# A change to a kernel

A Trainium2 kernel in Tile for eight cores. Each change is traced through the code before it is run; then its result is given, and at the end why.

## The inputs

From the reference program:

~~~python
D_MODEL = 1024
BATCH = 1
SEQ = 256
DEPTH = 1
GRID_W = 64
RET_HEADS = 4
RET_DK = 64
RET_DV = 64
NAT_HEADS = 4
NAT_DIM = 64
NAT_KH = 8
NAT_KW = 16
HGRN_HEADS = 4
HGRN_DK = 64
HGRN_DV = 64
DIFF_HEADS = 4
DIFF_DQK = 64
DIFF_DV = 128
N_BRANCH = 4
CHUNK = 64
Q_BLOCK = 128
N_EXPERTS = 64
TOP_K = 8
N_GROUPS = 8
TOPK_GROUPS = 4
EXPERT_HIDDEN = 256
SHARED_HIDDEN = 256
ROUTED_SCALE = 2.5
MOE_BLOCK = 128
EPS = 1e-5
MASK_VALUE = -1e30
ALPHA = (2.0 * DEPTH) ** 0.25
BETA = (8.0 * DEPTH) ** -0.25
RET_QK = RET_HEADS * RET_DK
RET_V = RET_HEADS * RET_DV
NAT_W = NAT_HEADS * NAT_DIM
HGRN_K = HGRN_HEADS * HGRN_DK
HGRN_V = HGRN_HEADS * HGRN_DV
DIFF_QK = DIFF_HEADS * 2 * DIFF_DQK
DIFF_V = DIFF_HEADS * DIFF_DV
SPLITS = (RET_QK, RET_QK, RET_V, RET_V,
          NAT_W, NAT_W, NAT_W,
          HGRN_K, HGRN_K, HGRN_K, HGRN_V, HGRN_V,
          DIFF_QK, DIFF_QK, DIFF_V)
IN_WIDTH = sum(SPLITS)
kernel_name = 'hybrid_gated_encoder_block'
def setup_float32(seed: int = 0) -> dict:
    key = jax.random.key(0)
    ks = iter(jax.random.split(key, 32))
    nrm = lambda shape, scale: scale * jax.random.normal(next(ks), shape, jnp.float32)
    L, D = DEPTH, D_MODEL
    return {
        'x': nrm((BATCH, SEQ, D), 1.0),
        'ln_in_g': 1.0 + nrm((D,), 0.02),
        'ln_in_b': nrm((D,), 0.02),
        'w_in': nrm((L, D, IN_WIDTH), D ** -0.5),
        'w_gate': nrm((L, D, N_BRANCH * D), D ** -0.5),
        'b_gate': nrm((L, N_BRANCH * D), 0.1),
        'w_br_ret': nrm((L, RET_V, D), RET_V ** -0.5),
        'w_br_nat': nrm((L, NAT_W, D), NAT_W ** -0.5),
        'w_br_hgrn': nrm((L, HGRN_V, D), HGRN_V ** -0.5),
        'w_br_diff': nrm((L, DIFF_V, D), DIFF_V ** -0.5),
        'w_out': nrm((L, D, D), BETA * D ** -0.5),
        'ret_gn': 1.0 + nrm((L, RET_HEADS, RET_DV), 0.02),
        'nat_rpb': nrm((L, NAT_HEADS, 2 * NAT_KH - 1, 2 * NAT_KW - 1), 0.1),
        'hgrn_lb': nrm((L, 2, HGRN_K), 1.0),
        'hgrn_gn': 1.0 + nrm((L, HGRN_HEADS, HGRN_DV), 0.02),
        'diff_lambda': nrm((L, 4, DIFF_DQK), 0.1),
        'diff_subln': 1.0 + nrm((L, DIFF_HEADS, DIFF_DV), 0.02),
        'ln1_g': 1.0 + nrm((L, D), 0.02),
        'ln1_b': nrm((L, D), 0.02),
        'w_router': nrm((L, D, N_EXPERTS), D ** -0.5),
        'router_bias': nrm((L, N_EXPERTS), 0.01),
        'w_e_gate': nrm((L, N_EXPERTS, D, EXPERT_HIDDEN), D ** -0.5),
        'w_e_up': nrm((L, N_EXPERTS, D, EXPERT_HIDDEN), D ** -0.5),
        'w_e_down': nrm((L, N_EXPERTS, EXPERT_HIDDEN, D), BETA * EXPERT_HIDDEN ** -0.5),
        'w_s_gate': nrm((L, D, SHARED_HIDDEN), D ** -0.5),
        'w_s_up': nrm((L, D, SHARED_HIDDEN), D ** -0.5),
        'w_s_down': nrm((L, SHARED_HIDDEN, D), BETA * SHARED_HIDDEN ** -0.5),
        'ln2_g': 1.0 + nrm((L, D), 0.02),
        'ln2_b': nrm((L, D), 0.02),
    }
def setup_float32(seed=0):
    import zlib
    import numpy as np
    out = dict(_drawn_inputs(seed))
    spreads = {}
    factors = {'ret_gn': 3.95,
     'nat_rpb': 3.574,
     'hgrn_gn': 4.619,
     'diff_subln': 3.894,
     'ln2_g': 3.112,
     'ln2_b': 2.739}
    for name, (base, spread) in spreads.items():
        noise = np.random.default_rng([zlib.crc32(name.encode()), seed]).standard_normal(out[name].shape)
        drawn = base * np.exp(spread * noise) if base else spread * noise
        out[name] = jnp.asarray(drawn.astype(out[name].dtype))
    for name, factor in factors.items():
        out[name] = (out[name] * factor).astype(out[name].dtype)
    return out
def setup_inputs():
    return {k: jnp.asarray(v).astype(jnp.bfloat16) for k, v in setup_float32(0).items()}
~~~

## The kernel

This version passes the check below. Parts that the changes do not touch are left out, as marked.

~~~python
import math
from contextlib import ExitStack
import concourse.bass as bass
from concourse import mybir
BF = mybir.dt.bfloat16
F32 = mybir.dt.float32
F16 = mybir.dt.float16
I32 = mybir.dt.int32
U16 = mybir.dt.uint16
AF = mybir.ActivationFunctionType
OP = mybir.AluOpType
AXX = mybir.AxisListType.X
G8 = [list(range(8))]
AX = ("core_a", "core_b", "hbm")
EPS = 1e-5
ALPHA = 2.0 ** 0.25
SL = 64
NB = 256 // SL - 1
NL = 6
SLOTS = [(0, 1024, 64), (256, 1280, 64), (2048, 3072, 128), (2304, 3136, 128), (768, 3584, 128),
         (2816, 3648, 128), (512, 1536, 64), (2560, 4096, 128), (1792, 4160, 128)]
def input_shard_spec():
    e = (None, AX, None, None)
    return {
        "w_e_gate": e, "w_e_up": e, "w_e_down": e,
        "w_br_ret": (None, None, AX), "w_br_nat": (None, None, AX),
        "w_br_hgrn": (None, None, AX), "w_br_diff": (None, None, AX),
        "w_out": (None, AX, None),
        "w_s_gate": (None, None, AX), "w_s_up": (None, None, AX), "w_s_down": (None, AX, None),
    }
def kernel(tc, ins, outs):
    with ExitStack() as st:
        _body(st, tc, ins, outs)
def _body(st, tc, ins, outs):
    nc = tc.nc
    V, A, PE, PL, SP = nc.vector, nc.scalar, nc.tensor, nc.gpsimd, nc.sync
    cp = st.enter_context(tc.sbuf_pool(name="cp", bufs=1))
    wk = st.enter_context(tc.sbuf_pool(name="wk", bufs=2))
    ps = st.enter_context(tc.psum_pool(name="ps", bufs=8))
    def T(shape, dt, name, tag=None):
        return cp.tile(shape, dt, name=name, tag=tag or name)
    def PS(name, dt=F32):
        return ps.tile([128, 512 if dt == F32 else 1024], dt, name=name, tag="ps")
# ... lines 44 to 49 left out
    warm = T([128, 256], F16, "warm")
    for i, v in enumerate((id16, idb)):
        PL.memset(v[:], 0.0)
        tc.keep_in_program_order(PL.affine_select(out=v[:], in_=v[:], pattern=[[1, 128]], compare_op=OP.not_equal, fill=1.0, base=0, channel_multiplier=-1))
# ... lines 54 to 59 left out
    A.dma_start(out=rows[0:8, :], in_=ins["ln_in_g"][:].rearrange("(k p) -> k p", p=128))
    A.dma_start(out=rows[8:16, :], in_=ins["ln_in_b"][:].rearrange("(k p) -> k p", p=128))
    xo = T([128, 256], BF, "xo")
    for t in range(2):
        A.dma_start(out=xo[t * 64:(t + 1) * 64, :], in_=ins["x"][0, bass.ds(pid * 16 + t * 128, 16), :].rearrange("pp (q j) -> q pp j", q=4))
# ... lines 65 to 69 left out
    def bulk(out, in_, depth=4):
        d = SP.dma_start(out=out, in_=in_)
        if len(chain) >= depth:
            tc.add_manual_dep(d.ins, chain[-depth].ins.name,
                              mybir.DependencyInfo(mybir.DependencyClass.Sync, mybir.DependencyReason.DATA),
                              reason="limit the transfers in flight")
        chain.append(d)
# ... lines 77 to 102 left out
    def load_expert(e):
        for hf in range(2):
            ks = slice(hf * 4, hf * 4 + 4)
            bulk(weg(e)[:, ks, :], ins["w_e_gate"][0, e].rearrange("(k p) n -> p k n", p=128)[:, ks, :])
            bulk(weu(e)[:, ks, :], ins["w_e_up"][0, e].rearrange("(k p) n -> p k n", p=128)[:, ks, :])
        for hf in range(2):
            bulk(wed(e)[:, hf, :], ins["w_e_down"][0, e].rearrange("(k p) n -> p k n", p=128)[:, hf, :])
# ... lines 110 to 114 left out
    V.memset(antf[:], 0.0)
    PL.affine_select(out=antf[:], in_=antf[:], pattern=[[1, 128]], compare_op=OP.not_equal, fill=1.0, base=-127, channel_multiplier=1)
    anti = T([128, 128], BF, "anti")
    V.memset(anti[:], 0.0)
    for hb in range(2):
        PL.affine_select(out=anti[:], in_=anti[:], pattern=[[1, 128]], compare_op=OP.not_equal, fill=1.0, base=-63 - 128 * hb, channel_multiplier=1)
    scr = wall[:, 5, :].bitcast(F32)
    dist = scr[:, 0:512].bitcast(I32)
    PL.iota(dist.rearrange("p (a b) -> p a b", a=2), [[-128, 2], [1, 256]], base=0, channel_multiplier=-1)
    jj = wk.tile([128, 64], I32, name="jj", bufs=1)
    ii = wk.tile([128, 64], I32, name="ii", bufs=1)
    PL.iota(jj[:], [[0, 64]], base=0, channel_multiplier=1)
    PL.iota(ii[:].rearrange("p (a b) -> p a b", a=2), [[0, 2], [1, 32]], base=0, channel_multiplier=0)
    cji = wk.tile([128, 64], I32, name="cji", bufs=1)
    PL.iota(cji[:], [[1, 64]], base=0, channel_multiplier=0)
    bsi = T([128, 129], I32, "bsi")
    PL.iota(bsi[:, 0:128].rearrange("p (a b c) -> p a b c", a=2, b=4), [[64, 2], [0, 4], [1, 16]], base=0, channel_multiplier=0)
    PL.iota(bsi[:, 128:129], [[0, 1]], base=0, channel_multiplier=1)
    one16 = T([128, 128], F16, "one16")
    V.memset(one16[:], 1.0)
    tri = T([128, 128], F16, "tri")
    PL.affine_select(out=tri[:], in_=one16[:], pattern=[[1, 128]], compare_op=OP.is_gt, fill=0.0, base=0, channel_multiplier=-1)
    ioi = T([128, NB + 1, SL], I32, "ioi")
    PL.iota(ioi[:].rearrange("p a s -> p (a s)"), [[1, (NB + 1) * SL]], base=-1000, channel_multiplier=0)
    PL.dma_start(out=rows[16:48, :], in_=ins["b_gate"][0].rearrange("(k p) -> k p", p=128))
    PL.dma_start(out=rows[48:52, :], in_=ins["diff_subln"][0])
    PL.dma_start(out=rows[52:56, 0:64], in_=ins["ret_gn"][0])
    PL.dma_start(out=rows[52:56, 64:128], in_=ins["hgrn_gn"][0])
    rpb = T([128, 2, 4, 64], BF, "rpb")
    for r in range(4):
# ... lines 145 to 147 left out
        src = _reap(src[:, a0:a0 + 64], [[1, 64], [31, 4], [1, 64]])
        PL.dma_start(out=rpb[64 * (r % 2):64 * (r % 2) + 64, r // 2, :, :], in_=src)
    lamb = T([128, 256], BF, "lamb")
    PL.dma_start(out=lamb[:], in_=ins["diff_lambda"][0].rearrange("a b -> (a b)").unsqueeze(0).to_broadcast([128, 256]))
    vecs = T([128, 6, 256], BF, "vecs")
    for i, n in enumerate(["ln_in_g", "ln_in_b", "ln1_g", "ln1_b", "ln2_g", "ln2_b"]):
        src = ins[n][:] if n.startswith("ln_in") else ins[n][0]
        for t in range(2):
            PL.dma_start(out=vecs[t * 64:(t + 1) * 64, i, :], in_=_reap(src, [[256, 4], [0, 16], [1, 256]]))
    rbb = T([128, 64], BF, "rbb")
    PL.dma_start(out=rbb[:], in_=ins["router_bias"][0:1, :].to_broadcast([128, 64]))
    def keep_warm(n):
        w = PS("w")
        for i in range(n):
            tc.keep_in_program_order(PE.matmul(w[:, 0:256], lhsT=warm[:, 0:128], rhs=warm[:], start=True, stop=True))
    st6 = T([128, 2, 2, 6], F32, "st6")
    mv = T([128, 2, 2], F32, "mv")
    lnv = T([128, 2], F32, "lnv")
    rstd = T([128, 2], F32, "rstd")
    xn = T([128, 2, 1024], F16, "xn", "rv")
    for t in range(2):
        for c in range(2):
            V.bn_stats(st6[:, t, c, :], x_sb[:, t, c * 512:(c + 1) * 512])
        V.bn_aggr(mv[:, t, :], st6[:, t, :, :].rearrange("p a b -> p (a b)"))
        A.activation(lnv[:, t:t + 1], mv[:, t, 1:2], AF.Ln, bias=epst[:])
        A.activation(rstd[:, t:t + 1], lnv[:, t:t + 1], AF.Exp, scale=-0.5)
        V.tensor_scalar(xn[:, t, :], x_sb[:, t, :], mv[:, t, 0:1], rstd[:, t:t + 1], op0=OP.subtract, op1=OP.mult)
    keep_warm(14)
    colp = PS("colp", BF)
    PE.transpose(colp[:, 0:16], rows[0:16, :], idb[0:16, 0:16])
    cols = T([128, 64], F32, "cols")
    V.tensor_copy(cols[:, 0:16], colp[:, 0:16])
    hT = T([128, 8, 256], F16, "hT", "hT")
    tps = [PS("tpv", F16), PS("tpa", F16), PS("tpw", F16)]
    where = {0: (0, 0), 1: (0, 1), 2: (0, 2), 3: (0, 3), 4: (2, 0), 5: (1, 0), 6: (1, 1), 7: (1, 2)}
    KO = (0, 5, 1, 2, 6, 3, 7, 4)
    for t in range(2):
        for k in KO:
            i, c = where[k]
            c0 = c * 256 + t * 128
            PE.transpose(tps[i][:, c0:c0 + 128], xn[:, t, k * 128:(k + 1) * 128], id16[:])
    for k in KO:
        i, c = where[k]
        i = tps[i][:, c * 256:c * 256 + 256]
        if k < 5:
            V.tensor_scalar(hT[:, k, :], i, cols[:, k:k + 1], cols[:, 8 + k:9 + k], op0=OP.mult, op1=OP.add)
        else:
            A.activation(hT[:, k, :], i, AF.Identity, bias=cols[:, 8 + k:9 + k], scale=cols[:, k:k + 1])
    ln8 = T([128, 1], F32, "ln8")
    V.memset(ln8[:], -math.log(8.0))
    hc4 = T([128, 4, 3], F32, "hc4")
# ... lines 199 to 204 left out
    hcol = T([128, 6], F32, "hcol")
    def head_cols():
        colp2 = PS("colp2", BF)
        PE.transpose(colp2[:, 0:64], rows[:], idb[0:64, 0:64])
        V.tensor_copy(cols[:, 16:64], colp2[:, 16:64])
        V.tensor_scalar(hcol[:, 0:1], cols[:, bass.ds(h + 48, 1)], 0.8, None, op0=OP.mult)
        V.tensor_copy(hcol[:, 1:2], cols[:, bass.ds(h + 52, 1)])
        for b in range(4):
            V.tensor_scalar(hcol[:, 2 + b:3 + b], cols[:, bass.ds(pid + (16 + b * 8), 1)], -1.0, None, op0=OP.mult)
    thr = T([128, NL - 1], F32, "thr")
    for lv in range(1, NL):
        V.memset(thr[:, lv - 1:lv], float(2 ** (lv - 1)))
    ybuf = T([128, 2, 256], F16, "ybuf")
    V.memset(ybuf[:], 0.0)
    onesq = T([128, 128], BF, "onesq")
    gate = T([128, 4, 256], F16, "gate")
    gps = [PS("gp0"), PS("gp1")]
    for g in gps:
        V.memset(g[:, 0:1], 0.0)
    def gate_mm(b, ks):
        for k in ks:
            tc.keep_in_program_order(PE.matmul(gps[b // 2][:, (b % 2) * 256:(b % 2 + 1) * 256], lhsT=wgt[:, k, b, :], rhs=hT[:, k, :],
                                               start=(k == 0), stop=(k == 7)))
    def gates(half):
        hb = slice(half * 2, half * 2 + 2)
        lg = scr[:, 2048:3072].rearrange("p (b n) -> p b n", b=4)
        for b in (half * 2, half * 2 + 1):
            A.activation(lg[:, b, :], gps[half][:, (b % 2) * 256:(b % 2 + 1) * 256], AF.Exp, bias=hcol[:, 2 + b:3 + b], scale=-1.0)
        A.activation(lg[:, hb, :], lg[:, hb, :], AF.Ln, bias=1.0)
        A.activation(gate[:, hb, :], lg[:, hb, :], AF.Exp, scale=-1.0)
    def rms_tail(oall, g_col, out, mult):
        osq = wk.tile([128, 256], BF, name="osq", bufs=1)
        A.activation(osq[:], oall, AF.Square)
        msp = PS("msp")
        PE.matmul(msp[:, 0:256], lhsT=onesq[:], rhs=osq[:], start=True, stop=True)
        rs = wk.tile([128, 256], F32, name="rs", bufs=1)
        if mult is not None:
            tt = wk.tile([128, 256], F32, name="tt", tag="sg2", bufs=1)
            V.scalar_tensor_tensor(tt[:], oall, g_col, mult, op0=OP.mult, op1=OP.mult)
        A.activation(rs[:], msp[:, 0:256], AF.Ln, bias=epst[:])
        A.activation(rs[:], rs[:], AF.Exp, scale=-0.5)
        if mult is None:
            V.scalar_tensor_tensor(out, oall, g_col, rs[:], op0=OP.mult, op1=OP.mult)
        else:
            V.tensor_tensor(out, tt[:], rs[:], op=OP.mult)
    def proj(out, s, n, rhs_of_k):
        for k in KO:
            PE.matmul(out, lhsT=wq[:, k, s:s + n, :].rearrange("p s n -> p (s n)"), rhs=rhs_of_k(k), start=(k == KO[0]), stop=(k == KO[-1]))
# ... lines 253 to 257 left out
    def own_norm(z, g, b, outs_, warm=0):
        s6 = wk.tile([128, 6], F32, name="s6")
        tc.keep_in_program_order(V.bn_stats(s6[:], z))
        m2 = wk.tile([128, 2], F32, name="m2")
        V.bn_aggr(m2[:], s6[:])
        V.scalar_tensor_tensor(m2[:, 1:2], m2[:, 0:1], m2[:, 0:1], m2[:, 1:2], op0=OP.mult, op1=OP.add)
        sp = PS("stp")
        PE.matmul(sp[:, 0:2], lhsT=bsel[:], rhs=m2[:], start=True, stop=True)
        keep_warm(warm)
        m3 = wk.tile([128, 2], F32, name="m3")
        V.tensor_copy(m3[:], sp[:, 0:2])
        rs1 = wk.tile([128, 1], F32, name="rs1")
        V.scalar_tensor_tensor(rs1[:], m3[:, 0:1], m3[:, 0:1], m3[:, 1:2], op0=OP.mult, op1=OP.subtract)
        zn = wk.tile([128, 256], F32, name="zn", tag="PQ6", bufs=1)
        A.activation(rs1[:], rs1[:], AF.Ln, bias=epst[:], scale=-1.0)
        V.scalar_tensor_tensor(zn[:], z, m3[:, 0:1], g, op0=OP.subtract, op1=OP.mult)
        A.activation(rs1[:], rs1[:], AF.Exp, scale=-0.5)
        for o in outs_:
            V.scalar_tensor_tensor(o, zn[:], rs1[:], b, op0=OP.mult, op1=OP.add)
    def split16(v, hl):
        V.tensor_copy(hl[0][:], v[:])
        V.tensor_tensor(hl[1][:], v[:], hl[0][:], op=OP.subtract)
    ah = T([128, 256], F32, "ah")
    ahl = [T([128, 256], F16, "ah_hi"), T([128, 256], F16, "ah_lo")]
    def own_in():
        own_norm(xo[:], vecs[:, 0, :], vecs[:, 1, :], [ah[:]], warm=12)
        V.tensor_scalar(ah[:], ah[:], ALPHA, None, op0=OP.mult)
        split16(ah, ahl)
    fwd = lambda k: hT[:, k, :]
    rev = lambda k: hT[:, k, ::-1]
    qk = T([64, 2, 256], F16, "qk")
    vt = T([128, 2, 192], F16, "vt")
    with tc.If(pid < 4) as arm:
        V.memset(onesq[:], 0.0)
        V.memset(onesq[0:64, 0:64], 1.0 / 64)
        V.memset(onesq[64:128, 64:128], 1.0 / 64)
        V.tensor_scalar(jj[:], jj[:], 31, None, op0=OP.bitwise_and)
        xr = wk.tile([128, 64], I32, name="xr", bufs=1)
        V.tensor_tensor(xr[:], ii[:], jj[:], op=OP.bitwise_xor)
        gt = wk.tile([128, 64], F32, name="gt", bufs=1)
        V.tensor_tensor(gt[:], ii[:], jj[:], op=OP.is_gt)
        xf = wk.tile([128, 64], F32, name="xf", bufs=1)
        V.tensor_copy(xf[:], xr[:])
        V.tensor_tensor(xf[:], xf[:], gt[:], op=OP.mult)
        lm = wk.tile([128, NL, 64], U16, name="lm", bufs=1)
        V.tensor_scalar(lm[:, 0, :], xr[:], 0.0, None, op0=OP.is_equal)
        V.tensor_tensor(lm[:, 1:NL, :], xf[:].unsqueeze(1).to_broadcast([128, NL - 1, 64]),
                        thr[:].unsqueeze(2).to_broadcast([128, NL - 1, 64]), op=OP.is_ge)
        dm = wall[:, 6, 4096:5120].bitcast(F32)
        dz = scr[:, 512:1024]
        V.tensor_scalar(dz, dist, hc[:, 1:2], None, op0=OP.mult)
        V.scalar_tensor_tensor(dm, dist, hc[:, 0:1], dz, op0=OP.mult, op1=OP.min)
        A.activation(dm, dm, AF.Exp, bias=ln8[:])
        V.tensor_scalar(dz, dist, 0.0, 0.125, op0=OP.is_equal, op1=OP.mult)
        V.tensor_tensor(dm, dm, dz, op=OP.add)
        fp = PS("fp")
        proj(fp[0:64, 0:256], 2, 1, fwd)
        proj(fp[64:128, 0:256], 3, 1, rev)
        proj(fp[0:64, 256:512], 8, 1, fwd)
        proj(fp[64:128, 256:512], 8, 1, rev)
        fe = wall[:, 6, 5120:6144].bitcast(F32)
        fh = (slice(0, 256), slice(256, 512))
        for c in fh:
            A.activation(fe[:, c], fp[:, c], AF.Exp, scale=-1.0)
        for c in fh:
            A.activation(fe[:, c], fe[:, c], AF.Ln, bias=1.0)
        for c in fh:
            A.activation(fe[:, c], fe[:, c], AF.Exp, scale=-1.0)
        uu = fe[:, 0:256]
        q0 = wk.tile([128, 256], F16, name="q0", bufs=1)
        PQ = [wk.tile([128, 2, 256], F16, name=f"PQ{i}", tag=f"PQ{i}", bufs=1) for i in range(8)]
        QL, PR = [p[:, 0, :] for p in PQ], [p[:, 1, :] for p in PQ]
        V.tensor_scalar(QL[0], uu, -1.0, 1.0, op0=OP.mult, op1=OP.add)
        V.tensor_tensor(q0[:], fp[:, 256:512], fe[:, 256:512], op=OP.mult)
        V.tensor_tensor(PR[0], q0[:], uu, op=OP.mult)
        rp = PS("rp")
        proj(rp[0:64, 0:256], 0, 1, fwd)
        proj(rp[0:64, 256:512], 1, 1, fwd)
        V.tensor_copy(qk[:].rearrange("p a b -> p (a b)"), rp[0:64, :])
        vp = PS("vp")
        for t in range(2):
            for k in range(8):
                PE.matmul(vp[:, t * 192:t * 192 + 128], lhsT=hT[:, k, t * 128:(t + 1) * 128],
                          rhs=wq[:, k, 6:8, :].rearrange("p s n -> p (s n)"), start=(k == 0), stop=(k == 7))
        A.copy(vt[:, :, 0:128], vp[:, 0:384].rearrange("p (a b) -> p a b", a=2)[:, :, 0:128])
        vr = PS("vr")
        for t in range(2):
            PE.matmul(vr[:, t * 64:t * 64 + 64], lhsT=antf[:], rhs=vt[:, 1 - t, 64:128], start=True, stop=True)
        A.copy(vt[:, :, 128:192], vr[:, 0:128].rearrange("p (a b) -> p a b", a=2))
        gp2 = PS("gp2")
        proj(gp2[:, 0:256], 4, 2, fwd)
        sg = wk.tile([128, 256], F32, name="sg", tag="sg", bufs=1)
        A.activation(sg[:], gp2[:, 0:256], AF.Exp, scale=-1.0)
        A.activation(sg[:], sg[:], AF.Ln, bias=1.0)
        A.activation(sg[:], sg[:], AF.Exp, scale=-1.0)
        V.tensor_tensor(sg[:], gp2[:, 0:256], sg[:], op=OP.mult)
        head_cols()
        S32 = [wk.tile([128, 2, 32], F16, name=f"S32{d}", bufs=1) for d in range(2)]
        S128 = [wk.tile([128, 2, 128], F16, name=f"S128{d}", bufs=1) for d in range(2)]
        SX = [wk.tile([128, 128], F16, name=f"SX{d}", bufs=1) for d in range(2)]
        for d in range(2):
            V.memset(S32[d][:], 0.0)
            V.memset(S128[d][:], 0.0)
        def small_level(lv, K, Q):
            for d in range(2):
                lp = PS(f"lp{d}")
                ln = slice(64 * d, 64 * d + 64)
                for t in range(2):
                    for b in range(4):
                        c0 = t * 128 + b * 32
                        PE.matmul(lp[32 * b:32 * b + 32, t * 32:(t + 1) * 32], lhsT=K[ln, c0:c0 + 32], rhs=Q[ln, c0:c0 + 32],
                                  start=True, stop=True, skip_group_check=True)
                V.copy_predicated(S32[d][:].rearrange("p a b -> p (a b)"), lm[:, lv, :], lp[:, 0:64])
        small_level(0, QL[0], q0[:])
        tot = uu
        for lv in range(8):
            B = 1 << lv
            K, Q = QL[lv], PR[lv]
            if lv < 5:
                small_level(lv + 1, K, Q)
            elif lv == 5:
                for d in range(2):
                    lp = PS(f"lp{d}")
                    ln = slice(64 * d, 64 * d + 64)
                    for t in range(2):
                        for m in range(2):
                            c0 = t * 128 + m * 64
                            PE.matmul(lp[64 * m:64 * m + 32, t * 32:(t + 1) * 32], lhsT=K[ln, c0:c0 + 32], rhs=Q[ln, c0 + 32:c0 + 64],
                                      start=True, stop=True, skip_group_check=True)
                    for m in range(2):
                        A.copy(S128[d][64 * m:64 * m + 32, :, 64 * m + 32:64 * m + 64],
                               lp[64 * m:64 * m + 32, 0:64].rearrange("p (t i) -> p t i", t=2))
            elif lv == 6:
                for d in range(2):
                    lp = PS(f"lp{d}")
                    ln = slice(64 * d, 64 * d + 64)
                    for t in range(2):
                        PE.matmul(lp[0:64, t * 64:(t + 1) * 64], lhsT=K[ln, t * 128:t * 128 + 64], rhs=Q[ln, t * 128 + 64:t * 128 + 128],
                                  start=True, stop=True, skip_group_check=True)
                    A.copy(S128[d][0:64, :, 64:128], lp[0:64, 0:128].rearrange("p (t i) -> p t i", t=2))
            else:
                for d in range(2):
                    lp = PS(f"lp{d}")
                    ln = slice(64 * d, 64 * d + 64)
                    PE.matmul(lp[:, 0:128], lhsT=K[ln, 0:128], rhs=Q[ln, 128:256], start=True, stop=True)
                    A.copy(SX[d][:], lp[:, 0:128])
            gate_mm(lv // 2, range(lv % 2 * 4, lv % 2 * 4 + 4))
            if lv == 7:
                break
            nb = 128 // B
            pq = lambda l, o, du: _reap(PQ[l][:, 0, o:256], [PQ[l][:].ap[0], [256 + du, 2], [2 * B, nb], [1, B]])
            tf = _reap(tot[:, 1:2], [tot.ap[0], [-1, 2], [2, nb], [0, B]])
            V.tensor_tensor(pq(lv + 1, 0, B), pq(lv, 0, B), tf, op=OP.mult)
            A.copy(pq(lv + 1, B, -B), pq(lv, B, -B))
            tv = tot.rearrange("p (n s) -> p n s", s=2)
            if lv < 6:
                nt = wk.tile([128, nb], F32, name=f"tot{lv}", bufs=1)
                V.tensor_tensor(nt[:], tv[:, :, 0], tv[:, :, 1], op=OP.mult)
                tot = nt[:]
            if lv == 4:
                for d in range(2):
                    for b in range(4):
                        (A.copy if d == 0 else V.tensor_copy)(S128[d][32 * b:32 * b + 32, :, 32 * b:32 * b + 32], S32[d][32 * b:32 * b + 32, :, :])
        op_ = PS("op_")
        for half in range(2):
            o = op_[64:128, half * 128:(half + 1) * 128]
            for d in range(2):
                t = half if d == 0 else 1 - half
                vs = slice(64 + 64 * d, 128 + 64 * d)
                step = 1 if d == 0 else -1
                PE.matmul(o, lhsT=vt[:, t, vs], rhs=S128[d][:, t, ::step], start=(d == 0), stop=(d == 1 and t == 0), skip_group_check=True)
                if t == 1:
                    PE.matmul(o, lhsT=vt[:, 0, vs], rhs=SX[d][:, ::step], start=False, stop=(d == 1), skip_group_check=True)
        sp_ = PS("sp_")
        for t in range(2):
            PE.matmul(sp_[:, t * 256:(t + 1) * 256], lhsT=qk[:, 1, t * 128:(t + 1) * 128], rhs=qk[:, 0, :], start=True, stop=True)
        s16 = wk.tile([128, 512], F16, name="s16", bufs=1)
        V.tensor_tensor(s16[:], sp_[:], dm, op=OP.mult)
        for t in range(2):
            PE.matmul(op_[0:64, 0:256], lhsT=vt[:, t, 0:64], rhs=s16[:, t * 256:(t + 1) * 256], start=(t == 0), stop=(t == 1))
        oall = op_[:, 0:256]
        rms_tail(oall, hcol[:, 1:2], ybuf[:, 0, :], sg[:])
    with arm.Else():
        V.memset(onesq[:], 1.0 / 128)
        db = wk.tile([128, 512], BF, name="db", tag="PQ5", bufs=1)
        dd = scr[:, 512:1024]
        V.tensor_scalar(dd, dist, hc[:, 2:3], None, op0=OP.mult)
        V.scalar_tensor_tensor(db[:], dd, -1.0, dd, op0=OP.mult, op1=OP.min)
        cpi = wk.tile([128, 1], I32, name="cpi", bufs=1)
        V.tensor_copy(cpi[:], jj[:, 0:1])
        V.tensor_scalar(cpi[:], cpi[:], 63, None, op0=OP.bitwise_and)
        cpf = wk.tile([128, 1], F32, name="cpf", bufs=1)
        V.tensor_copy(cpf[:], cpi[:])
        V.tensor_scalar(cpf[:], cpf[:], -1.0, 55.0, op0=OP.mult, op1=OP.add)
        V.tensor_scalar(cpf[:], cpf[:], 0.0, 48.0, op0=OP.max, op1=OP.min)
        cjf = wk.tile([128, 64], F32, name="cjf", bufs=1)
        V.tensor_copy(cjf[:], cji[:])
        V.tensor_scalar(cjf[:], cjf[:], cpf[:], None, op0=OP.subtract)
        c1 = wk.tile([128, 64], F32, name="c1", bufs=1)
        V.tensor_scalar(c1[:], cjf[:], 0.0, None, op0=OP.is_ge)
        cm = wk.tile([128, 64], U16, name="cm", bufs=1)
        V.scalar_tensor_tensor(cm[:], cjf[:], 16.0, c1[:], op0=OP.is_lt, op1=OP.mult)
        nb8 = wk.tile([128, 8, 64], BF, name="nb8", tag="PQ3", bufs=1)
        V.memset(nb8[:], -8e30)
        r8 = wk.tile([128, 8, 64], BF, name="r8", tag="PQ4", bufs=1)
        V.tensor_scalar(r8[:], rpb[:].rearrange("p a b c -> p (a b) c"), 8.0, None, op0=OP.mult)
        V.copy_predicated(nb8[:], cm[:].unsqueeze(1).to_broadcast([128, 8, 64]), r8[:])
        lp_ = wk.tile([128, 2, 64], F32, name="lp_", bufs=1)
        lv4 = lamb[:].rearrange("p (a b c) -> p a b c", a=2, b=2)
        V.tensor_tensor(lp_[:], lv4[:, :, 0, :], lv4[:, :, 1, :], op=OP.mult)
        ls = wk.tile([128, 2], F32, name="ls", bufs=1)
        V.tensor_reduce(ls[:], lp_[:], axis=AXX, op=OP.add)
        A.activation(ls[:], ls[:], AF.Exp)
        lam = wk.tile([128, 1], F32, name="lam", bufs=1)
        V.scalar_tensor_tensor(lam[:], ls[:, 0:1], 0.2, ls[:, 1:2], op0=OP.add, op1=OP.subtract)
        qp = PS("qp")
        proj(qp[:, 0:256], 2, 2, fwd)
        proj(qp[:, 256:512], 4, 2, fwd)
        dqk = wk.tile([128, 2, 256], F16, name="dqk", bufs=1)
        V.tensor_copy(dqk[:].rearrange("p a b -> p (a b)"), qp[:])
        rp = PS("rp")
        proj(rp[0:64, 0:256], 0, 1, fwd)
        proj(rp[0:64, 256:512], 1, 1, fwd)
        A.copy(qk[:].rearrange("p a b -> p (a b)"), rp[0:64, :])
        sc = [PS(f"sc{m}") for m in range(3)]
        for m in range(3):
            for t in range(2):
                o = sc[m][:, t * 256:(t + 1) * 256]
                i0 = t * 128
                if m == 2:
                    PE.matmul(o, lhsT=qk[:, 0, i0:i0 + 128], rhs=qk[:, 1, :], start=True, stop=False)
                    PE.matmul(o, lhsT=anti[:], rhs=nb8[:, t * 4:t * 4 + 4, :].rearrange("p a b -> p (a b)"), start=False, stop=True)
                else:
                    ln = slice(64 * m, 64 * m + 64)
                    PE.matmul(o, lhsT=dqk[ln, 0, i0:i0 + 128], rhs=dqk[ln, 1, :], start=True, stop=False)
                    PE.matmul(o, lhsT=idb[:], rhs=db[:, t * 256:(t + 1) * 256], start=False, stop=True)
        vp = PS("vp")
        for t in range(2):
            for k in range(8):
                PE.matmul(vp[:, t * 192:t * 192 + 192], lhsT=hT[:, k, t * 128:(t + 1) * 128],
                          rhs=wq[:, k, 6:9, :].rearrange("p s n -> p (s n)"), start=(k == 0), stop=(k == 7))
        A.copy(vt[:].rearrange("p a b -> p (a b)"), vp[:, 0:384])
        for b in range(3):
            gate_mm(b, range(8))
        head_cols()
        mx = wk.tile([128, 3, 2], F32, name="mx", bufs=1)
        rsum = wk.tile([128, 3, 2], F32, name="rsum", bufs=1)
        ex = [wk.tile([128, 2, 256], F16, name=f"ex{m}", tag=f"PQ{m}", bufs=1) for m in range(3)]
        for m in range(3):
            V.tensor_reduce(mx[:, m, :], sc[m][:].rearrange("p (a b) -> p a b", a=2), axis=AXX, op=OP.max)
            V.tensor_scalar(mx[:, m, :], mx[:, m, :], -0.125, None, op0=OP.mult)
            for t in range(2):
                A.activation(ex[m][:, t, :], sc[m][:, t * 256:(t + 1) * 256], AF.Exp, bias=mx[:, m, t:t + 1], scale=0.125,
                             accum_out=rsum[:, m, t:t + 1])
            V.reciprocal(rsum[:, m, :], rsum[:, m, :])
        V.tensor_scalar(rsum[:, 1, :], rsum[:, 1, :], lam[:], None, op0=OP.mult)
        pT = wall[:, 6, 5120:6144].bitcast(F16).rearrange("p (a b c) -> p a b c", a=2, b=2)
        for w, m in enumerate((0, 2)):
            tpp = PS("tpp", F16)
            for t in range(2):
                if m == 0:
                    V.tensor_scalar(ex[1][:, t, :], ex[1][:, t, :], rsum[:, 1, t:t + 1], None, op0=OP.mult)
                    V.scalar_tensor_tensor(ex[0][:, t, :], ex[0][:, t, :], rsum[:, 0, t:t + 1], ex[1][:, t, :], op0=OP.mult, op1=OP.subtract)
                else:
                    V.tensor_scalar(ex[2][:, t, :], ex[2][:, t, :], rsum[:, 2, t:t + 1], None, op0=OP.mult)
                for jt in range(2):
                    PE.transpose(tpp[:, jt * 256 + t * 128:jt * 256 + t * 128 + 128], ex[m][:, t, jt * 128:(jt + 1) * 128], id16[:])
            (V.tensor_copy if w == 0 else A.copy)(pT[:, w, :, :].rearrange("p a b -> p (a b)"), tpp[:, 0:512])
        gate_mm(3, range(4))
        pv = PS("pv")
        pn = PS("pn")
        for jt in range(2):
            PE.matmul(pv[:, 0:256], lhsT=vt[:, jt, 64:192], rhs=pT[:, 0, jt, :], start=(jt == 0), stop=(jt == 1))
        for jt in range(2):
            PE.matmul(pn[0:64, 0:256], lhsT=vt[:, jt, 0:64], rhs=pT[:, 1, jt, :], start=(jt == 0), stop=(jt == 1))
        gate_mm(3, range(4, 8))
        V.tensor_copy(ybuf[0:64, 1, :], pn[0:64, 0:256])
        rms_tail(pv[:, 0:256], hcol[:, 0:1], ybuf[:, 0, :], None)
    yall = T([128, 8, 2, 256], F16, "yall", "yall")
    with tc.collective(replica_groups=G8, shared_outs=[yall[:]], sems=1) as cc:
        (r0,) = cc.sems
        i0 = cc.remote_dma_broadcast_einops(yall[:, :, 0, :], ybuf[:, 0, :], remote_sem=r0, repeat="R p f -> S p R f")
        i1 = cc.remote_dma_broadcast_einops(yall[0:64, :, 1, :], ybuf[0:64, 1, :], remote_sem=r0, repeat="R p f -> S p R f")
        cc.wait_inc(r0, 32, acquire=[yall[:]])
    for half in range(2):
        gates(half)
    keep_warm(16)
    for e in range(5, 8):
        load_expert(e)
    mb = [PS("mb0"), PS("mb1")]
    for c in range(4):
        f, l = c == 0, c == 3
        PE.matmul(mb[0][:, 0:256], lhsT=wA[0:64, c, :], rhs=yall[0:64, c, 0, :], start=f, stop=l, skip_group_check=True)
        PE.matmul(mb[1][:, 0:256], lhsT=wA[64:128, c, :], rhs=yall[64:128, c, 0, :], start=f, stop=l, skip_group_check=True)
    for c in range(4):
        f, l = c == 0, c == 3
        PE.matmul(mb[1][:, 256:512], lhsT=wD[:, c, :], rhs=yall[:, 4 + c, 0, :], start=f, stop=l, skip_group_check=True)
    for c in range(4):
        f, l = c == 0, c == 3
        PE.matmul(mb[0][:, 256:512], lhsT=wN[:, c, :], rhs=yall[0:64, 4 + c, 1, :], start=f, stop=l, skip_group_check=True)
    m16 = T([128, 256], F16, "m16")
    def to_owners(name, evac, mid, res):
        pm = T([128, 2, 1024], F16, "pm" + name, "pm")
        rv = T([128, 8, 256], F16, "rv" + name, "rv")
        evac(pm)
        sm = PS("sm" + name)
        with tc.collective(replica_groups=G8, shared_outs=[rv[:]], sems=1) as cc:
            (r,) = cc.sems
            cc.remote_dma_broadcast_einops(rv[:], pm[:], remote_sem=r, rearrange="R (S pp) t (q j) -> S (t q pp) R j",
                                           sizes=dict(pp=16, q=4))
            cc.wait_inc(r, 16, acquire=[rv[:]])
        mid()
        rs_ = [v[:] for v in res] + [rv[:, r, :] for r in range(8)]
        for i, v in enumerate(rs_):
            PE.matmul(sm[:, 0:256], lhsT=id16[:], rhs=v, start=(i == 0), stop=(i == len(rs_) - 1))
        return sm
    def evac_m(pm):
        for t in range(2):
            ts = slice(t * 128, t * 128 + 128)
            mg = [wk.tile([128, 2, 128], F16, name=f"mg{a}") for a in range(2)]
            for a in range(2):
                V.tensor_tensor(mg[a][:], mb[a][:].rearrange("p (b n) -> p b n", b=2)[:, :, ts], gate[:, 2 * a:2 * a + 2, ts], op=OP.mult)
            V.tensor_tensor(mg[0][:], mg[0][:], mg[1][:], op=OP.add)
            V.tensor_tensor(m16[:, ts], mg[0][:, 0, :], mg[0][:, 1, :], op=OP.add)
            for n in range(2):
                pp = PS("pmp")
                PE.matmul(pp[:], lhsT=m16[:, ts], rhs=wo[:, n * 512:(n + 1) * 512], start=True, stop=True)
                (A.copy if (n == 0 or t == 0) else V.tensor_copy)(pm[:, t, n * 512:(n + 1) * 512], pp[:])
    sm = to_owners("1", evac_m, own_in, ahl)
    h16 = T([128, 256], F16, "h16")
    h1 = T([128, 256], F32, "h1")
    own_norm(sm[:, 0:256], vecs[:, 2, :], vecs[:, 3, :], [h16[:], h1[:]])
    V.tensor_scalar(h1[:], h1[:], ALPHA, None, op0=OP.mult)
    h1l = [T([128, 256], F16, "h1_hi"), T([128, 256], F16, "h1_lo")]
    split16(h1, h1l)
    htm = T([128, 2, 1024], F16, "htm", "yall")
    with tc.collective(replica_groups=G8, shared_outs=[htm[:]], sems=1) as cc:
        (r,) = cc.sems
# ... lines 596 to 598 left out
    for e in range(2):
# ... lines 600 to 604 left out
        for c in range(2):
            (V.tensor_copy if e == 0 else A.copy)(
                hTb[:].rearrange("p (c k e) n -> p e c k n", e=2, c=2)[:, e, c], tq[:, c * 512:(c + 1) * 512].rearrange("p (k n) -> p k n", k=2))
    hk = lambda k: hTb[:, k, :]
    hkt = lambda k, t: hTb[:, k, t * 128:(t + 1) * 128]
    iom = T([128, NB + 1, SL], F32, "iom")
    V.tensor_copy(iom[:], ioi[:])
# ... lines 612 to 615 left out
    sc_ = T([128, 128], F32, "sc_")
    A.activation(sc_[:], lgp[:, 0:128], AF.Exp, scale=-1.0)
    A.activation(sc_[:], sc_[:], AF.Ln, bias=1.0)
    A.activation(sc_[:], sc_[:], AF.Exp, scale=-1.0)
    tc.keep_in_program_order(A.preload_act_table_set("silu_and_others"))
    bi = T([128, 2, 64], F32, "bi")
    V.tensor_tensor(bi[:], sc_[:].rearrange("p (t e) -> p t e", t=2), rbb[:].unsqueeze(1).to_broadcast([128, 2, 64]), op=OP.add)
    D = [[PS(f"D{t}{n}") for n in range(2)] for t in range(2)]
    sgp = PS("gps")
# ... lines 625 to 627 left out
    ssl = wk.tile([32, 256], F16, name="ssl", bufs=1)
    A.activation(ssl[:], sgp[0:32, 0:256], AF.Silu)
    shid = wk.tile([32, 256], F16, name="shid", bufs=1)
# ... lines 631 to 666 left out
    def weights():
        V.tensor_scalar(ws[:], ws[:], 1e-20, None, op0=OP.add)
        V.reciprocal(ws[:], ws[:])
        for t in range(2):
            V.tensor_scalar(cl16[:, t, :], mk_[:, t, bass.ds(pid * 8, 8)], ws[:, t:t + 1], 2.5, op0=OP.mult, op1=OP.mult)
# ... lines 672 to 680 left out
    P = T([128, 2, 8, SL], F16, "P")
# ... lines 682 to 695 left out
        V.max_index(out=idx[:], in_max=top[:], in_values=cnt[:, 0:8])
# ... lines 697 to 710 left out
    PT = T([128, 4, 2, 128], F16, "PT")
    def gather(hf):
        for k2 in range(4):
            gp_ = PS("gps")
            for kk in range(2):
                k = k2 * 2 + kk
                for t in range(2):
                    PE.matmul(gp_[:, kk * 4 * SL:(kk + 1) * 4 * SL], lhsT=htm[:, t, k * 128:(k + 1) * 128],
                              rhs=P[:, t, 4 * hf:4 * hf + 4, :].rearrange("p e s -> p (e s)"), start=(t == 0), stop=(t == 1))
            (A.copy if k2 % 2 == 0 else V.tensor_copy)(xg[:, hf, 2 * k2:2 * k2 + 2, :].rearrange("p k n -> p (k n)"), gp_[:, 0:8 * SL])
# ... lines 721 to 735 left out
    def gate_up(p):
# ... lines 737 to 745 left out
        sl = wk.tile([128, 4 * SL], F32, name="sl", tag=f"PQ{p % 2}", bufs=1)
        A.activation(sl[:], gu[:, 0:4 * SL], AF.Silu)
        hids[p] = wk.tile([128, 2, 2, SL], F16, name="hid", tag=f"PQ{2 + p % 2}", bufs=1)
        V.tensor_tensor(hids[p][:].rearrange("p a b c -> p (a b c)"), gu[:, 4 * SL:8 * SL], sl[:], op=OP.mult)
    def down(p):
        ys[p] = wk.tile([128, 1024], F16, name="y", tag=f"y{p % 2}", bufs=1)
        for n in range(2):
            yp = PS("yp")
            for ht in range(2):
                for i in range(2):
                    PE.matmul(yp[SL * i:SL * i + SL, :], lhsT=hids[p][:, i, ht, :], rhs=wed(2 * p + i)[:, ht, n * 512:(n + 1) * 512],
                              start=(ht == 0), stop=(ht == 1), skip_group_check=True)
            if n == 0:
                V.tensor_scalar(ys[p][0:2 * SL, 0:512], yp[0:2 * SL, :], wsl[0:2 * SL, p:p + 1], None, op0=OP.mult)
            else:
                A.activation(ys[p][0:2 * SL, 512:1024], yp[0:2 * SL, :], AF.Copy, scale=wsl[0:2 * SL, p:p + 1])
    def scatter(p, last):
        for t in range(2):
            for n in range(2):
                PE.matmul(D[t][n][:], lhsT=PT[0:2 * SL, p, t, :], rhs=ys[p][0:2 * SL, n * 512:(n + 1) * 512], start=False, stop=last, skip_group_check=True)
    def extra_steps(e, blk):
        X = {}
        def w1(shape, dt, name):
            return wk.tile(shape, dt, name=name, bufs=1)
        def pick():
            P2 = X["P2"] = w1([128, 2, SL], F16, "P2")
            io = iom[:, bass.ds(blk, 1), :].rearrange("p a s -> p (a s)")
            V.tensor_tensor(P2[:], io.unsqueeze(1).to_broadcast([128, 2, SL]), pos[:, :, bass.ds(e, 1)].to_broadcast([128, 2, SL]), op=OP.is_equal)
            X["c2"] = w1([128, 2], F16, "c2")
            V.tensor_copy(X["c2"][:].unsqueeze(2), cl16[:, :, bass.ds(e, 1)])
# ... lines 776 to 793 left out
        def gu():
            g_ = PS("gu")
            for u in range(2):
                for ht in range(2):
                    c0 = u * 2 * SL + ht * SL
                    for k in range(8):
                        o0 = u * 2048 + k * 256 + ht * 128
                        PE.matmul(g_[:, c0:c0 + SL], lhsT=wall[:, bass.ds(e, 1), o0:o0 + 128].rearrange("p a n -> p (a n)"), rhs=X["xg"][:, k, :],
                                  start=(k == 0), stop=(k == 7))
            sl = w1([128, 2 * SL], F32, "sl2")
            A.activation(sl[:], g_[:, 0:2 * SL], AF.Silu)
            X["hid"] = w1([128, 2, SL], F16, "hid2")
            V.tensor_tensor(X["hid"][:].rearrange("p a b -> p (a b)"), g_[:, 2 * SL:4 * SL], sl[:], op=OP.mult)
        def dn():
            y2 = X["y"] = w1([SL, 1024], F16, "y2")
            for n in range(2):
                yp = PS("yp")
                for ht in range(2):
                    o0 = 4096 + ht * 1024 + n * 512
                    PE.matmul(yp[0:SL, :], lhsT=X["hid"][:, ht, :], rhs=wall[:, bass.ds(e, 1), o0:o0 + 512].rearrange("p a n -> p (a n)"),
                              start=(ht == 0), stop=(ht == 1))
                if n == 0:
                    V.tensor_scalar(y2[:, 0:512], yp[0:SL, :], X["ws"][:], None, op0=OP.mult)
                else:
                    A.activation(y2[:, 512:1024], yp[0:SL, :], AF.Copy, scale=X["ws"][:])
        def back():
            for t in range(2):
                for n in range(2):
                    PE.matmul(D[t][n][:], lhsT=X["PT"][:, t * 128:(t + 1) * 128], rhs=X["y"][:, n * 512:(n + 1) * 512], start=False, stop=False, skip_group_check=True)
# ... lines 823 to 850 left out
            with tc.If(cu > 0):
                for f in extra_steps(u % 8, u // 8 + 1):
                    f()
    scatter(3, True)
    def evac_f(pm):
        for t in range(2):
            for n in range(2):
                (V.tensor_copy if n == 0 else A.copy)(pm[:, t, n * 512:(n + 1) * 512], D[t][n][:])
        tc.keep_in_program_order(A.preload_act_table_set("natural_log_exp_and_others"))
    sm2 = to_owners("2", evac_f, lambda: keep_warm(12), h1l)
    ov = T([128, 256], BF, "ov")
    own_norm(sm2[:, 0:256], vecs[:, 4, :], vecs[:, 5, :], [ov[:]])
    oa = T([128, 2, 1024], BF, "oa", "hT")
    with tc.collective(replica_groups=G8, shared_outs=[oa[:]], sems=1) as cc:
        (r,) = cc.sems
        cc.remote_dma_broadcast_einops(oa[:], ov[:], remote_sem=r, repeat="R (t q pp) j -> S (R pp) t (q j)", sizes=dict(t=2, q=4, pp=16))
        cc.wait_inc(r, 16, acquire=[oa[:]])
    SP.dma_start(out=outs[0][0].rearrange("(t p) d -> p t d", p=128), in_=oa[:])
def _reap(ap, dims):
    return bass.AP(tensor=ap.tensor, offset=ap.offset, ap=[list(d) for d in dims], runtime_checks=ap.runtime_checks)
~~~

## The check

Each version is built for the chip and then run in the instruction-level simulator with its race detector on. The run must end, and the outputs must be finite and agree with the reference within bounds. A version can fail by a data race, a semaphore race, a deadlock, NaN or inf, wrong values, a read of memory that it has not written, or a refusal by the build. The simulator fills memory that was never written with NaN and refuses most reads of bytes that still belong to an earlier tile. Tile gives a tile its slot at its first write; tiles of one tag take their slots in the order in which the code first writes them, while other ready work may be reordered; a deadlock over slots is found when the kernel is built.

## Change 1, to the kernel above

~~~diff
--- before.py
+++ after.py
@@ -156,8 +156,10 @@
             PL.dma_start(out=vecs[t * 64:(t + 1) * 64, i, :], in_=_reap(src, [[256, 4], [0, 16], [1, 256]]))
     rbb = T([128, 64], BF, "rbb")
     PL.dma_start(out=rbb[:], in_=ins["router_bias"][0:1, :].to_broadcast([128, 64]))
+    wps = [PS("w0")]
+    V.memset(wps[0][:, 0:1], 0.0)
     def keep_warm(n):
-        w = PS("w")
+        w = wps[0]
         for i in range(n):
             tc.keep_in_program_order(PE.matmul(w[:, 0:256], lhsT=warm[:, 0:128], rhs=warm[:], start=True, stop=True))
     st6 = T([128, 2, 2, 6], F32, "st6")
@@ -186,6 +188,8 @@
             i, c = where[k]
             c0 = c * 256 + t * 128
             PE.transpose(tps[i][:, c0:c0 + 128], xn[:, t, k * 128:(k + 1) * 128], id16[:])
+        if t == 0:
+            keep_warm(6)
     for k in KO:
         i, c = where[k]
         i = tps[i][:, c * 256:c * 256 + 256]
@@ -280,7 +284,7 @@
     ah = T([128, 256], F32, "ah")
     ahl = [T([128, 256], F16, "ah_hi"), T([128, 256], F16, "ah_lo")]
     def own_in():
-        own_norm(xo[:], vecs[:, 0, :], vecs[:, 1, :], [ah[:]], warm=12)
+        own_norm(xo[:], vecs[:, 0, :], vecs[:, 1, :], [ah[:]], warm=4)
         V.tensor_scalar(ah[:], ah[:], ALPHA, None, op0=OP.mult)
         split16(ah, ahl)
     fwd = lambda k: hT[:, k, :]
@@ -344,14 +348,6 @@
         for t in range(2):
             PE.matmul(vr[:, t * 64:t * 64 + 64], lhsT=antf[:], rhs=vt[:, 1 - t, 64:128], start=True, stop=True)
         A.copy(vt[:, :, 128:192], vr[:, 0:128].rearrange("p (a b) -> p a b", a=2))
-        gp2 = PS("gp2")
-        proj(gp2[:, 0:256], 4, 2, fwd)
-        sg = wk.tile([128, 256], F32, name="sg", tag="sg", bufs=1)
-        A.activation(sg[:], gp2[:, 0:256], AF.Exp, scale=-1.0)
-        A.activation(sg[:], sg[:], AF.Ln, bias=1.0)
-        A.activation(sg[:], sg[:], AF.Exp, scale=-1.0)
-        V.tensor_tensor(sg[:], gp2[:, 0:256], sg[:], op=OP.mult)
-        head_cols()
         S32 = [wk.tile([128, 2, 32], F16, name=f"S32{d}", bufs=1) for d in range(2)]
         S128 = [wk.tile([128, 2, 128], F16, name=f"S128{d}", bufs=1) for d in range(2)]
         SX = [wk.tile([128, 128], F16, name=f"SX{d}", bufs=1) for d in range(2)]
@@ -368,6 +364,14 @@
                         PE.matmul(lp[32 * b:32 * b + 32, t * 32:(t + 1) * 32], lhsT=K[ln, c0:c0 + 32], rhs=Q[ln, c0:c0 + 32],
                                   start=True, stop=True, skip_group_check=True)
                 V.copy_predicated(S32[d][:].rearrange("p a b -> p (a b)"), lm[:, lv, :], lp[:, 0:64])
+        gp2 = PS("gp2")
+        proj(gp2[:, 0:256], 4, 2, fwd)
+        sg = wk.tile([128, 256], F32, name="sg", tag="sg", bufs=1)
+        A.activation(sg[:], gp2[:, 0:256], AF.Exp, scale=-1.0)
+        A.activation(sg[:], sg[:], AF.Ln, bias=1.0)
+        A.activation(sg[:], sg[:], AF.Exp, scale=-1.0)
+        V.tensor_tensor(sg[:], gp2[:, 0:256], sg[:], op=OP.mult)
+        head_cols()
         small_level(0, QL[0], q0[:])
         tot = uu
         for lv in range(8):
@@ -385,7 +389,7 @@
                             PE.matmul(lp[64 * m:64 * m + 32, t * 32:(t + 1) * 32], lhsT=K[ln, c0:c0 + 32], rhs=Q[ln, c0 + 32:c0 + 64],
                                       start=True, stop=True, skip_group_check=True)
                     for m in range(2):
-                        A.copy(S128[d][64 * m:64 * m + 32, :, 64 * m + 32:64 * m + 64],
+                        (A.copy if d == 0 else V.tensor_copy)(S128[d][64 * m:64 * m + 32, :, 64 * m + 32:64 * m + 64],
                                lp[64 * m:64 * m + 32, 0:64].rearrange("p (t i) -> p t i", t=2))
             elif lv == 6:
                 for d in range(2):
@@ -394,14 +398,21 @@
                     for t in range(2):
                         PE.matmul(lp[0:64, t * 64:(t + 1) * 64], lhsT=K[ln, t * 128:t * 128 + 64], rhs=Q[ln, t * 128 + 64:t * 128 + 128],
                                   start=True, stop=True, skip_group_check=True)
-                    A.copy(S128[d][0:64, :, 64:128], lp[0:64, 0:128].rearrange("p (t i) -> p t i", t=2))
+                    (A.copy if d == 0 else V.tensor_copy)(S128[d][0:64, :, 64:128], lp[0:64, 0:128].rearrange("p (t i) -> p t i", t=2))
             else:
                 for d in range(2):
                     lp = PS(f"lp{d}")
                     ln = slice(64 * d, 64 * d + 64)
                     PE.matmul(lp[:, 0:128], lhsT=K[ln, 0:128], rhs=Q[ln, 128:256], start=True, stop=True)
-                    A.copy(SX[d][:], lp[:, 0:128])
-            gate_mm(lv // 2, range(lv % 2 * 4, lv % 2 * 4 + 4))
+                    (A.copy if d == 0 else V.tensor_copy)(SX[d][:], lp[:, 0:128])
+            if lv < 4:
+                gate_mm(lv, range(8))
+            if lv == 5:
+                sp_ = PS("sp_")
+                for t in range(2):
+                    PE.matmul(sp_[:, t * 256:(t + 1) * 256], lhsT=qk[:, 1, t * 128:(t + 1) * 128], rhs=qk[:, 0, :], start=True, stop=True)
+                s16 = wk.tile([128, 512], F16, name="s16", bufs=1)
+                V.tensor_tensor(s16[:], sp_[:], dm, op=OP.mult)
             if lv == 7:
                 break
             nb = 128 // B
@@ -417,8 +428,10 @@
             if lv == 4:
                 for d in range(2):
                     for b in range(4):
-                        (A.copy if d == 0 else V.tensor_copy)(S128[d][32 * b:32 * b + 32, :, 32 * b:32 * b + 32], S32[d][32 * b:32 * b + 32, :, :])
+                        PL.tensor_copy(S128[d][32 * b:32 * b + 32, :, 32 * b:32 * b + 32], S32[d][32 * b:32 * b + 32, :, :])
         op_ = PS("op_")
+        for t in range(2):
+            PE.matmul(op_[0:64, 0:256], lhsT=vt[:, t, 0:64], rhs=s16[:, t * 256:(t + 1) * 256], start=(t == 0), stop=(t == 1))
         for half in range(2):
             o = op_[64:128, half * 128:(half + 1) * 128]
             for d in range(2):
@@ -428,13 +441,7 @@
                 PE.matmul(o, lhsT=vt[:, t, vs], rhs=S128[d][:, t, ::step], start=(d == 0), stop=(d == 1 and t == 0), skip_group_check=True)
                 if t == 1:
                     PE.matmul(o, lhsT=vt[:, 0, vs], rhs=SX[d][:, ::step], start=False, stop=(d == 1), skip_group_check=True)
-        sp_ = PS("sp_")
-        for t in range(2):
-            PE.matmul(sp_[:, t * 256:(t + 1) * 256], lhsT=qk[:, 1, t * 128:(t + 1) * 128], rhs=qk[:, 0, :], start=True, stop=True)
-        s16 = wk.tile([128, 512], F16, name="s16", bufs=1)
-        V.tensor_tensor(s16[:], sp_[:], dm, op=OP.mult)
-        for t in range(2):
-            PE.matmul(op_[0:64, 0:256], lhsT=vt[:, t, 0:64], rhs=s16[:, t * 256:(t + 1) * 256], start=(t == 0), stop=(t == 1))
+        keep_warm(3)
         oall = op_[:, 0:256]
         rms_tail(oall, hcol[:, 1:2], ybuf[:, 0, :], sg[:])
     with arm.Else():
@@ -541,7 +548,8 @@
         cc.wait_inc(r0, 32, acquire=[yall[:]])
     for half in range(2):
         gates(half)
-    keep_warm(16)
+    keep_warm(10)
+    own_in()
     for e in range(5, 8):
         load_expert(e)
     mb = [PS("mb0"), PS("mb1")]
@@ -572,18 +580,19 @@
             PE.matmul(sm[:, 0:256], lhsT=id16[:], rhs=v, start=(i == 0), stop=(i == len(rs_) - 1))
         return sm
     def evac_m(pm):
+        tt_ = lambda *a, **k: tc.keep_in_program_order(V.tensor_tensor(*a, **k))
         for t in range(2):
             ts = slice(t * 128, t * 128 + 128)
             mg = [wk.tile([128, 2, 128], F16, name=f"mg{a}") for a in range(2)]
             for a in range(2):
-                V.tensor_tensor(mg[a][:], mb[a][:].rearrange("p (b n) -> p b n", b=2)[:, :, ts], gate[:, 2 * a:2 * a + 2, ts], op=OP.mult)
-            V.tensor_tensor(mg[0][:], mg[0][:], mg[1][:], op=OP.add)
-            V.tensor_tensor(m16[:, ts], mg[0][:, 0, :], mg[0][:, 1, :], op=OP.add)
+                tt_(mg[a][:], mb[a][:].rearrange("p (b n) -> p b n", b=2)[:, :, ts], gate[:, 2 * a:2 * a + 2, ts], op=OP.mult)
+            tt_(mg[0][:], mg[0][:], mg[1][:], op=OP.add)
+            tt_(m16[:, ts], mg[0][:, 0, :], mg[0][:, 1, :], op=OP.add)
             for n in range(2):
                 pp = PS("pmp")
                 PE.matmul(pp[:], lhsT=m16[:, ts], rhs=wo[:, n * 512:(n + 1) * 512], start=True, stop=True)
                 (A.copy if (n == 0 or t == 0) else V.tensor_copy)(pm[:, t, n * 512:(n + 1) * 512], pp[:])
-    sm = to_owners("1", evac_m, own_in, ahl)
+    sm = to_owners("1", evac_m, lambda: keep_warm(14), ahl)
     h16 = T([128, 256], F16, "h16")
     h1 = T([128, 256], F32, "h1")
     own_norm(sm[:, 0:256], vecs[:, 2, :], vecs[:, 3, :], [h16[:], h1[:]])
~~~

### Trace

1. The diff in order:
 - `wps = [PS("w0")]` with a one-column V memset; `keep_warm` reuses that tile. One "ps" slot of 8 becomes long-lived.
 - `keep_warm(6)` after the t=0 transposes; `warm=4` in `own_in`.
 - If arm: the `gp2`/`sg`/`head_cols` block moves below the `small_level` definition.
 - `S128[1]` and `SX[1]` evacuations go to V for d=1.
 - `gate_mm(lv, range(8))` runs for lv 0..3; `sp_`/`s16` move to lv 5.
 - The S32 to S128 copies go to PL.
 - The retention matmuls into `op_[0:64]` move before the loop over `half`; `keep_warm(3)` is added.
 - `own_in()` moves to after `keep_warm(10)`; `mid` becomes `keep_warm(14)`.
 - `evac_m`: its V tensor_tensors are kept in program order.

2. Is `w0` sound as memory? V writes `wps[0][:, 0:1]` and PE later writes `w[:, 0:256]`, start and stop both True. V and PE touch one bank, so a collision is the question: both go through the same tile, and Tile's tracker serializes two engines on one bank, so the first matmul waits for the memset. After that only PE writes it, with one full row tile (`warm` has 128 rows), and nothing reads it. The memset comes before the `tc.If`, so the tile has its slot before an arm touches it. The same form serves `gps`, with `V.memset(g[:, 0:1], 0.0)`.

3. Slots: is there a point where one fewer slot closes a cycle?
 - Front: w0, colp, three `tps`: five. `gps` makes seven, while `colp` and `tps` are freed by evacuations that need no later tile.
 - If arm: w0 and two `gps` leave five. `fp`, `rp`, `vp`, `vr`, `gp2`, `colp2` each end in a V or A read. `fp` ends at `V.tensor_tensor(q0[:], fp[:, 256:512], ...)`, needing no later slot. The `lp0`/`lp1` pairs each end in their own copy; `sp_` ends at `s16`; `op_` and `msp` come last.
 - Else arm: w0, two `gps`, `qp`, `rp` and three `sc` reach exactly eight. `qp` ends at the `dqk` copy and `rp` at the `qk` copy. The `sc` matmuls need those copies as inputs, and the copies need no slot beyond their own. `vp` and `colp2` then take the two freed slots and end in copies. By `tpp`, `vp` or an `sc` has been freed; `pv`, `pn` and `msp` follow the end of `sc`.
 Slots are taken from a free pool: `gps` already outlives far more than eight allocations in the If arm, so a long-lived tile does not block a rotation.

4. Slots after the arms. `gates` ends `gps`; `own_in` holds w0 and `stp`; then `mb` is two, `pmp` up to two rotating. `sm` is written only after `mid`. In the expert phase `D` takes four and w0 one, leaving three. `gather` has one `gp_` at a time ended by its copy; `down` has a `yp` per n; `gu` is one. The counts, slots_back and part of extra_steps are left out, so their peak cannot be formed; in the printed lines each tile ends in an evacuation that wants no further slot.

5. `gate_mm` by hand. Before, lv 0 and 1 did gate 0 in halves. Now lv 0 does b=0, k 0..7; lv 1 b=1; lv 2 b=2; lv 3 b=3. All 32 products still occur once. The Trainium skill's PSUM page says `first_mm` clears the bits of the whole bank on the written quadrants: b=1 with k=0 clears the bits of `gps[0]`, but group b=0 already has its stop, and only bits, not data, are cleared. Both groups write one bank of one tile, where two TensorE instructions get queue order, and that prevents interleaving. `wgt` and `hT` are the same inputs.

6. `op_` bank. The group into partitions 0..63 (t=0 start, t=1 stop) now precedes those in 64..127. Could the latter's start break the former? The quadrants differ (0,1 against 2,3), and the PSUM page calls groups in different quadrants independent. In the upper half: half 0 runs d=0,t=0 start; d=1,t=1; then SX stop. Half 1 runs d=0,t=1 start; SX; d=1,t=0 stop. Half 0 has ended before half 1 clears. `s16` is written at lv 5, before this use.

7. The moved `sp_`/`s16`. `qk` was written from `rp` before the loop. `dm` lies in `wall[:, 6, 4096:5120]`, written by `V.tensor_tensor(dm, dm, dz, op=OP.add)`; is it overwritten before lv 5? Experts 5..7 load only after the arms, and `fe` uses 5120:6144 of the same slab. The reader moves earlier, which is the safe direction. `s16` has one tile under its name and no early reuse.

8. PL copies. Operands are S128 and S32, both SBUF F16, shapes [32,2,32], starts 0, 32, 64, 96. GpSimd may touch SBUF; no PSUM is involved. Is S32 final? `small_level` runs 0, then lv+1 for lv 0..4, so level 5 has run before the lv==4 copy. S128 was zeroed by V earlier. Later writes: for d=0, lv 5, m=1, rows 64..95, columns 96..127; the PL block for b=2 has columns 64..95, disjoint. The lv 6 block, rows 0..63, columns 64..127, misses PL blocks b=0,1 (columns 0..63). The final reader waits on all writers by Tile's dependencies. No PL copy reads what another PL copy wrote, so the GPSIMD page's warning on unsynchronized cores does not bite.

9. V evacuations for d=1. Sources are F32 PSUM `lp`, outputs F16 SBUF, one PSUM input each, equal shapes: [32,2,32], [64,2,64], [128,128]. SX[1] is wholly written before `rhs=SX[d][:, ::step]`. In lv 5 the copies read rows 64m..64m+31, exactly those the matmuls wrote.

10. `gp2` move. `hT` and `wq` are still the sources; `sg` is read only by `rms_tail`, as is `hcol[:, 1:2]`, and `hcol` biases come before `gates`. `gp2` is read by the exp and then by the multiply, after which it is free. No matching wait was removed with the block.

11. `own_in` earlier. It reads `xo`, `vecs`, `bsel` and `epst`. The definition of `bsel` is among unprinted lines, but moving within the code after both arms stays after the helper definitions. `zn` uses tag PQ6, bufs 1: the If arm's PQ6 is last read in the level loop, before `zn` is written outside. `ah`, `ah_hi`, `ah_lo` are written before `res` is read in `to_owners`. The new `mid` touches only w0. Is `own_in` called twice? `to_owners("1", ...)` now passes `lambda: keep_warm(14)`, so once. It uses Ln and Exp like `gates`.

12. `tt_` ordering. For t=0 the products, the sum, then `m16`; t=1 after. `mg0`/`mg1` have bufs 2, one pair per t. The copies and `pmp` matmuls are not pinned against a later V product, so no cycle forms with code order. The six warm matmuls between the transposes depend on nothing pending.

13. Correction to step 2's reach: `w0` is touched by `keep_warm(3)` only in the If arm. Is the Else path left waiting? Tile schedules an If as a unit, and `ybuf[0:64, 1, :]` is likewise written in one arm alone and read after, so such asymmetric accesses meet the same accounting.

14. Weighing: no certain fault found. The riskiest new thing is the permanent `w0` slot, with the expert phase down to three; the printed lines close it through evacuations such as `V.tensor_tensor(hids[p]...` and the `ys[p]` writes. The unprinted peak leaves some chance of a slot deadlock. The riskiest new access is the PL copy of S32, closed by level 5 running at lv 4 before it. The expectation is a pass.

Verdict before the run: it passes the check (chance of passing: 83 in 100).

### Result

The version deadlocked.

~~~text
concourse.bass_interp.DeadlockException: Deadlock detected!
Tile gps_1821 (needed by I-1789, BassTileConditionalBlock from kernel.py::857) is waiting for a slot of tag 'ps' of pool 'ps' (bufs=8); only 5 of that tag's slots are held (by D00_1161, D01_1162, D10_1163, D11_1164, w0_250), but this control-flow block can't start until as many are free as its body uses.
If the tiles on a line above must be live at the same time, raise bufs= for their tag or give some of them another tag.
Core 0, ins I-1900, InstMatmult from kernel.py::774 deadlocked waiting for instruction I-1896, InstMatmult from kernel.py::831 to start in instruction I-1900
Core 0, ins I-1901, InstMatmult from kernel.py::774 deadlocked waiting for instruction I-1897, InstMatmult from kernel.py::831 to start in instruction I-1901
Core 0, ins I-1906, InstTensorCopy from kernel.py::867 deadlocked waiting for instruction I-1900, InstMatmult from kernel.py::774 to complete in instruction I-1906
Core 0, ins I-1907, InstTensorCopy from kernel.py::867 deadlocked waiting for instruction I-1901, InstMatmult from kernel.py::774 to complete in instruction I-1907
Core 0, ins I-1910, InstLoadActFuncSet from kernel.py::868 deadlocked waiting for instruction I-1909, InstTensorCopy from kernel.py::867 to start in instruction I-1910
Core 0, ins I-1914, InstRemoteDMABroadcastHostgenTriggerAnt from kernel.py::574 deadlocked wai
~~~

## Trying a fix

Step 14 named this fault: the permanent `w0` with the expert phase down to three slots. The message lists D00_1161, D01_1162, D10_1163, D11_1164 and w0_250, so three of bufs=8 are free, and the block of I-1789, for which gps_1821 waits, needs more. `keep_warm(12)` in `to_owners("2", ...)` keeps w0_250 alive. A repair can end it before that block. The message is cut at "deadlocked wai".

~~~diff
--- before.py
+++ after.py
@@ -160,5 +160,5 @@
     V.memset(wps[0][:, 0:1], 0.0)
     def keep_warm(n):
-        w = wps[0]
+        w = wps[0] if wps else PS("w")
         for i in range(n):
             tc.keep_in_program_order(PE.matmul(w[:, 0:256], lhsT=warm[:, 0:128], rhs=warm[:], start=True, stop=True))
@@ -594,4 +594,5 @@
                 (A.copy if (n == 0 or t == 0) else V.tensor_copy)(pm[:, t, n * 512:(n + 1) * 512], pp[:])
     sm = to_owners("1", evac_m, lambda: keep_warm(14), ahl)
+    wps.clear()
     h16 = T([128, 256], F16, "h16")
     h1 = T([128, 256], F32, "h1")
~~~

The last use of w0 becomes `keep_warm(14)`, so only the four D tiles stay held across the block and four slots are free, as in the passing kernel. Later calls take a fresh "w" tile, also as there; left-out calls would too. The shared tile still serves the front, the arms and `own_in`. The remaining risk is a race or wrong value that the build's deadlock hid, chiefly in the Pool copies or the moved blocks; none shows in the printed lines. Chance of passing: 90 in 100.

The patched version passed the check.

The run confirms that ending `w0` after the first `to_owners` removes the deadlock, and no second fault showed; the patched version was not run on a chip. The patch cures the fault for the check. It gives up only the shared tile for later calls, such as `keep_warm(12)`, which take a fresh one as before the change. The printed code shows no other place to mend.

## Why change 1 failed

The deciding rule comes from the message: a control-flow block "can't start until as many are free as its body uses", so a tile held across it that its body does not use counts against the whole need at once. The `D` tiles end only in `evac_f`, and `w0` only in `keep_warm(12)`; both follow the block, so waiting frees nothing. Before the change, `w = PS("w")` gave each call a short-lived tile, and only the four `D` tiles were held there.

On a chip. The build stops while the instructions are being ordered, so no program exists and nothing reaches a chip.

The trace in hindsight. Step 4 went wrong. Its count was right: "`D` takes four and w0 one, leaving three". It then assumed that "each tile ends in an evacuation that wants no further slot" settles the matter, as if the body's tiles could take slots one by one. Step 13 even wrote that "Tile schedules an If as a unit", but applied it only to the first arms.

The printed code showed the pressure: `extra_steps` allocates `gu` and, in `dn`, two `yp` tiles, and the message names a further tile of the block, `gps`. The printed lines do not show how many of these the block needs at once. The message puts the need above three, and the patched version, which passed with the four `D` tiles held, puts it at no more than four.

Step 3's remark that `gps` outlives many allocations is true but does not bear on a block's reservation. Step 14 ranked the slot first and left some chance of a slot deadlock, yet said that the printed lines close it.

To carry over. When a per-call PSUM tile is turned into one reused tile, find its last use and, at each control-flow block between first and last use, compare the slots still free with what the whole body needs at once.
